# A change to a kernel

A Trainium2 kernel in Tile for eight cores. Each change is traced through the code before it is run; then its result is given, and at the end why.

## The inputs

From the reference program:

~~~python
D_MODEL = 1024
BATCH = 1
SEQ = 1024
DEPTH = 2
CHUNK = 64
N_MIXERS = 2
N_S5 = (DEPTH + 1) // 2
N_GLA = DEPTH // 2
S5_GROUP = 16
S5_GROUPS = D_MODEL // S5_GROUP
S5_STATE = 64
DT_MIN = 1e-3
DT_MAX = 1e-1
GLA_HEADS = 4
GLA_QK = D_MODEL // 2
GLA_DK = GLA_QK // GLA_HEADS
GLA_DV = D_MODEL // GLA_HEADS
GLA_GATE_RANK = 16
GLA_GATE_TAU = 16.0
GLA_IN = 2 * GLA_QK + D_MODEL + GLA_GATE_RANK + D_MODEL
D_FF = 4 * D_MODEL
EPS = 1e-6
kernel_name = "chunk_causal_s5_gla_hybrid"
~~~

The reference program's inputs, by name, type and shape, before any split over the cores:

~~~text
x: bfloat16 [1, 1024, 1024]
c: bfloat16 [1, 1024]
w_ada: bfloat16 [2, 1024, 6144]
b_ada: bfloat16 [2, 6144]
norm_mix: bfloat16 [2, 1024]
norm_mlp: bfloat16 [2, 1024]
s5_a_re: bfloat16 [1, 64, 64]
s5_a_im: bfloat16 [1, 64, 64]
s5_log_dt: bfloat16 [1, 64]
s5_b_re: bfloat16 [1, 64, 64, 16]
s5_b_im: bfloat16 [1, 64, 64, 16]
s5_c_re: bfloat16 [1, 64, 16, 64]
s5_c_im: bfloat16 [1, 64, 16, 64]
s5_d: bfloat16 [1, 1024]
s5_w_glu: bfloat16 [1, 1024, 2048]
gla_w_in: bfloat16 [1, 1024, 3088]
gla_w_gate2: bfloat16 [1, 16, 512]
gla_b_gate: bfloat16 [1, 512]
gla_g_norm: bfloat16 [1, 1024]
gla_w_out: bfloat16 [1, 1024, 1024]
w_ff1: bfloat16 [2, 1024, 4096]
w_ff2: bfloat16 [2, 4096, 1024]
norm_final: bfloat16 [1024]
~~~

## The kernel

This version passes the check below. Parts that the changes do not touch are left out, as marked.

~~~python
import math
from contextlib import ExitStack
import numpy as np
import concourse.bass as bass
import concourse.tile as tile
from concourse import mybir
from concourse.libnrt import PhysicalAddress
from concourse.replica_groups import get_dma_mask_from_physical, logical_to_physical_core_id
from concourse.kernels.custom_comms.mesh import tile_mesh_allgather_device, tile_mesh_alltoall_device
_R8 = ("core_a", "core_b", "hbm")
ALL = [list(range(8))]
BF = mybir.dt.bfloat16
F32 = mybir.dt.float32
ACT = mybir.ActivationFunctionType
OP = mybir.AluOpType
ET = mybir.EngineType
EPS = 1e-6
MAGIC = 12582912.0
TWO_PI = 6.2831845
def input_shard_spec():
    return {
        "s5_a_re": (None, _R8, None),
        "s5_a_im": (None, _R8, None),
        "s5_log_dt": (None, _R8),
        "s5_b_re": (None, _R8, None, None),
        "s5_b_im": (None, _R8, None, None),
        "s5_c_re": (None, _R8, None, None),
        "s5_c_im": (None, _R8, None, None),
        "s5_d": (None, _R8),
    }
def _route(arm, a, b):
    base = arm.logical - arm.logical % 8
    pa = logical_to_physical_core_id(base + a, arm.node_id_4)
    pb = logical_to_physical_core_id(base + b, arm.node_id_4)
    return PhysicalAddress.from_phys(pb, node_id=arm.node_id_4), get_dma_mask_from_physical(pa, pb)
def _const_tables():
# ... lines 37 to 52 left out
    cst = np.concatenate(
        [ident, rep, maskg, np.tile(pw, (128, 1)), np.tile(cidx, (128, 1)), mc, ms], axis=1
# ... lines 55 to 65 left out
def kernel(tc: tile.TileContext, ins: dict, outs: list) -> None:
    nc = tc.nc
    cst_np, pm_np, seg_np = _const_tables()
    CW = cst_np.shape[1]
# ... lines 70 to 80 left out
    ):
        pid = nc.partition_id()
        def W():
            return wp.tile([128, 4096], BF, name="wchunk", tag="W", bufs=12)
        def PA(name="pa"):
            return ps.tile([128, 512], F32, name=name, tag="A", bufs=6)
        def PT(name="pt"):
            return ps.tile([128, 1024], BF, name=name, tag="T", bufs=2)
        KEEP = {"cst", "identb", "pv", "neghalf", "half", "segt", "moda", "xtb", "junkA", "zr", "csb", "modo", "modm", "modo1", "modm1", "moda1", "mods", "nfb", "gnb", "wg2", "wglr", "gate02", "gate05", "ghl0", "ghl1", "rsx"}
        sched.enter_context(tc.manual_schedule(engines={ET.PE, ET.SP, ET.DVE, ET.Activation, ET.Pool}))
        phase = [ctx.enter_context(tc.sbuf_pool(name="s5p", bufs=1))]
        def T(shape, dt, name, tag=None, bufs=1):
            keep = name in KEEP or (name[:2] in ("A_", "rv", "ss", "rs") and name not in ("rsx", "ssx", "rsx1", "sst"))
            return (sb if keep else phase[0]).tile(shape, dt, name=name, tag=tag or name, bufs=bufs)
# ... lines 95 to 101 left out
        BB = T([128, 3, 8, 16], BF, "BB")
        Craw = T([128, 2, 64], BF, "Craw")
        xo = T([128, 8, 128], BF, "xo")
        xtb = T([128, 1024], BF, "xtb")
# ... lines 106 to 108 left out
        def dup(a):
            return a.unsqueeze(1).broadcast_to([8, 2, 64])
# ... lines 111 to 131 left out
        def sync_dep(d, on, why):
            tc.add_manual_dep(
                d.ins, on.ins.name,
                mybir.DependencyInfo(mybir.DependencyClass.Sync, mybir.DependencyReason.DATA),
                reason=why,
            )
        def big_dma(dst, src, hold=None):
            half = dst.shape[1] // 2
            for sl in (slice(0, half), slice(half, 2 * half)):
                d = nc.sync.dma_start(dst[:, sl], src[:, sl])
                if hold is not None:
                    sync_dep(d, hold, "a message goes first")
                    hold = None
                if len(big_dmas) >= 3:
                    sync_dep(d, big_dmas[-3], "bounded loads in flight")
                big_dmas.append(d)
        wada = []
        def load_wada(l, kh, hold=None):
            t = W()
            wada.append(t)
            big_dma(
                t[:, 0:3072].rearrange("p (ko c) -> p ko c", ko=4),
                ins["w_ada"][l, kh * 512 : kh * 512 + 512, bass.ds(pid * 768, 768)].rearrange(
                    "(ko p) c -> p ko c", p=128
                ),
                hold,
            )
        for kh in range(2):
            load_wada(0, kh)
            if kh == 1:
                nc.sync.dma_start(xo[:], xv[:, :, bass.ds(pid * 128, 128)])
        def load_cols(w2d, c0, hold=None):
            t = W()
            big_dma(
                t[:].rearrange("p (ko c) -> p ko c", ko=8),
                w2d[:, bass.ds(c0, 512)].rearrange("(ko p) c -> p ko c", p=128),
                hold,
            )
            return t[:].rearrange("p (ko c) -> p ko c", ko=8)
        def load_rows(w2d, r0):
            t = W()
            big_dma(
                t[:].rearrange("p (ko c) -> p ko c", ko=4),
                w2d[bass.ds(r0, 512), :].rearrange("(ko p) c -> p ko c", p=128),
            )
            return t[:].rearrange("p (ko c) -> p ko c", ko=4)
        nfb = T([128, 1024], BF, "nfb")
        gnb = T([128, 1024], BF, "gnb")
# ... lines 180 to 187 left out
        half = T([128, 1], F32, "half")
        nc.vector.memset(half[:], 0.5)
        E = T([128, 8, 15, 16], BF, "E")
# ... lines 191 to 205 left out
        identb = T([128, 128], BF, "identb")
        nc.vector.tensor_copy(identb[:], ident32)
        junkA = T([128, 1024], BF, "junkA")
        def rstd_of(dst, parts, width):
            v = T([128, width], F32, "rv", bufs=2)
            if len(parts) == 2:
                nc.gpsimd.tensor_scalar(v[:], parts[0], parts[1], EPS, OP.add, OP.add)
            else:
                nc.gpsimd.tensor_scalar(v[:], parts[0], EPS, None, OP.add)
            nc.gpsimd.tensor_tensor(dst, v[:], neghalf[:, 0:width], OP.pow)
# ... lines 216 to 232 left out
        nc.vector.scalar_tensor_tensor(trn[:], ai, 1.0 / (2.0 * math.pi), dt[:], OP.mult, OP.mult)
        def reduce_turns(dst, src, rnd):
            nc.vector.tensor_scalar(rnd, src, MAGIC, MAGIC, OP.add, OP.subtract)
            nc.vector.tensor_tensor(dst, src, rnd, OP.subtract)
# ... lines 237 to 293 left out
        CC = T([128, 2, 8, 16], BF, "CC")
        nc.scalar.copy(CC[:].rearrange("p i g h -> p (i g h)"), ptc[:, 0:256])
        Cn = CC[:, 0]
        pv = T([128, 64], F32, "pv")
# ... lines 298 to 311 left out
        f2 = T([128, 2, 8], F32, "f2")
# ... lines 313 to 325 left out
        )
        def s5_gather(k, dst, own):
            n = cs5.remote_dma_broadcast_einops(dst, own, remote_sem=cs5.sems[k], repeat="R p f -> S (R p) f")
            cs5.wait_inc(cs5.sems[k], n, acquire=[dst])
        ctr = T(gc, F32, "ctr")
        nc.gpsimd.tensor_tensor(ctr[:], ctn[:], crn[:], OP.subtract)
# ... lines 332 to 336 left out
        V = T([128, 8, 8, 16], BF, "V")
        Wm = T([128, 8, 8, 16], BF, "Wm")
        hb = [128, 4, 8, 16]
        def outer(eng, L, p0, M_, hf, name):
            gs = slice(hf * 4, hf * 4 + 4)
            o = T(hb, BF, name, bufs=2)
            eng.tensor_tensor(
                o[:], L[:, gs, p0 : p0 + 8].unsqueeze(3).broadcast_to(hb), M_[:, gs, :].unsqueeze(2).broadcast_to(hb), OP.mult
            )
            return o
# ... lines 347 to 401 left out
        def e_half(hf):
            gs = slice(hf * 4, hf * 4 + 4)
            for g in range(hf * 4, hf * 4 + 4):
                nc.tensor.transpose(ptev[:, g], E[:, g, 0:8, :].rearrange("p j h -> p (j h)"), identb[:])
            nc.scalar.copy(ETt[:, gs, 0:128], ptev[:, gs])
        def e_neg(hf):
            gs = slice(hf * 4, hf * 4 + 4)
            nc.vector.tensor_scalar(ETt[:, gs, 128:192], ptev[:, gs, 0:64], -1.0, None, OP.mult)
# ... lines 410 to 416 left out
        def vec(l, v):
            return mv[:, l, v * 8 : v * 8 + 8]
        Asc = {}
        def make_scales(l):
            for nm, v, base in (("mix", 1, 8), ("mlp", 4, 24)):
                a = T([128, 8], F32, "A_%s%d" % (nm, l))
                nc.vector.scalar_tensor_tensor(
                    a[:], vec(l, v), 1.0, pv[:, base + 8 * l : base + 8 * l + 8], OP.add, OP.mult
                )
                Asc[nm, l] = a
        own = T([128, 2, 8], F32, "own")
# ... lines 428 to 442 left out
        def gate_split(l):
            g2 = mv[:, l].rearrange("p (v k) -> p v k", v=6)[:, 2::3, :]
            hl = T([128, 2, 2, 8], BF, "ghl%d" % l)
            nc.vector.tensor_copy(hl[:, 0], g2)
            nc.vector.tensor_tensor(hl[:, 1], g2, hl[:, 0], OP.subtract)
            ghl[l] = hl
        def gate_mm(l, v):
            for n in range(2):
                pg = PA("gate_ps")
                for k in range(4):
                    kb = n * 4 + k
                    for i in range(2):
                        nc.tensor.matmul(
                            pg[:, k * 128 : k * 128 + 128],
                            ghl[l][:, i, v // 3, kb : kb + 1].broadcast_to([128, 128]), identb[:],
                            start=(i == 0), stop=(i == 1),
                        )
                gps[l, v, n] = pg
        def gate_out(l, v, scale=1.0):
            gt = T([128, 1024], F32, "gate%d%d" % (l, v))
            for n in range(2):
                nc.scalar.mul(gt[:, n * 512 : n * 512 + 512], gps[l, v, n][:], scale)
            gates[l, v] = gt
# ... lines 466 to 469 left out
        def usrc(g):
            return (ptu if g % 2 == 0 else ptu2)[:, g * 128 : g * 128 + 128]
# ... lines 472 to 486 left out
        M = T([128, 8, 128], BF, "M")
# ... lines 488 to 501 left out
        def m_out(hf, pm):
            nc.scalar.copy(M[:, hf * 4 : hf * 4 + 4, :].rearrange("p g c -> p (g c)"), pm[:])
        pms = [m_half(0), m_half(1)]
        Dd = T([128, 8, 128], BF, "Dd")
        for hf in range(2):
# ... lines 507 to 509 left out
            if hf == 0:
                nc.gpsimd.tensor_tensor(
                    Dd[:], ident32.unsqueeze(1).broadcast_to(gc), gsd[:, 2, :].unsqueeze(2).broadcast_to(gc), OP.mult
                )
        def w_half(hf):
            pwm = PA("wm_ps")
            gs = slice(hf * 4, hf * 4 + 4)
            nc.tensor.matmul(pwm[:], swp[:], V[:, gs].rearrange("p g t h -> p (g t h)"), start=True, stop=True)
            nc.scalar.copy(Wm[:, gs].rearrange("p g t h -> p (g t h)"), pwm[:])
        z = T([128, 8, 128], BF, "z")
        zin = T([128, 8, 128], BF, "zin")
# ... lines 521 to 523 left out
        for hf in range(2):
            pw1, pw2 = PA("w_ps"), PA("w2_ps")
            pws.append((pw1, pw2))
            for gg in range(4):
                g = hf * 4 + gg
                nc.tensor.matmul(pw1[:, gg * 128 : gg * 128 + 128], ETt[:, g, 0:128], u[:, g, :], start=True, stop=True)
                nc.tensor.matmul(pw2[:, gg * 128 : gg * 128 + 128], ETt[:, g, 64:192], u[:, g, :], start=True, stop=True)
        for hf in range(2):
            m_out(hf, pms[hf])
        pmod1 = mod_gemv(1)
        def rotate_in(hf):
            gs = slice(hf * 4, hf * 4 + 4)
            p1, p2 = (p[:].rearrange("p (g c) -> p g c", g=4) for p in pws[hf])
            nc.vector.tensor_tensor(zin[:, gs, :], p1, cosT[:, gs, :], OP.mult)
            nc.vector.tensor_tensor(zi2[:, gs, :], p2, sinT[:, gs, :], OP.mult)
            nc.vector.tensor_tensor(zin[:, gs, :], zin[:, gs, :], zi2[:, gs, :], OP.add)
        def scan_out(hf, eng):
            gs = slice(hf * 4, hf * 4 + 4)
            for g in range(hf * 4, hf * 4 + 4):
                nc.vector.tensor_tensor_scan(
                    z[:, g, :], mag[:, g, 15:16].broadcast_to([128, 128]), zin[:, g, :], 0.0, OP.mult, OP.add
                )
            eng.tensor_tensor(zc[:, gs, 1:129], z[:, gs, :], cosT[:, gs, :], OP.mult)
            eng.tensor_tensor(zs[:, gs, 1:129], z[:, gs, :], sinT[:, gs, :], OP.mult)
        def y_out(hf):
            py = PA("y_ps")
            for gg in range(4):
                g = hf * 4 + gg
                o = py[:, gg * 128 : gg * 128 + 128]
                nc.tensor.matmul(o, u[:, g, :], Dd[:, g, :], start=True, stop=False)
                nc.tensor.matmul(o, u[:, g, :], M[:, g, :], start=False, stop=False)
                nc.tensor.matmul(o, zc[:, g, 0:128], V[:, g].rearrange("p t h -> p (t h)"), start=False, stop=False)
                nc.tensor.matmul(o, zs[:, g, 0:128], Wm[:, g].rearrange("p t h -> p (t h)"), start=False, stop=True)
            return nc.scalar.activation(
                zt[:, :, hf * 4 : hf * 4 + 4, :].rearrange("p t g h -> p g t h"),
# ... lines 559 to 563 left out
        modo1 = T([128, 6], F32, "modo1")
        nc.vector.tensor_tensor(modo1[:], pmod1[:, 0:12:2], pv[:, 58:64], OP.add)
        nc.vector.tensor_tensor(modo1[:], pmod1[:, 1:12:2], modo1[:], OP.add)
        w_half(0)
# ... lines 568 to 574 left out
        make_scales(0)
        n_a2a = cs5.remote_dma_broadcast_einops(
            zr[:], zt[:].rearrange("p t g h -> p (t g h)"), remote_sem=cs5.sems[2], rearrange="R (S c) f -> S (R c) f"
        )
        cs5.wait_inc(cs5.sems[2], n_a2a, acquire=[zr[:]])
        pmt1 = PA("modT_ps")
        nc.tensor.transpose(pmt1[0:6, 0:128], modo1[:], ident32)
# ... lines 582 to 585 left out
        s5_gather(3, moda1[:], modm1[:])
        cblock.close()
        ctx.close()
        phase[0] = ctx.enter_context(tc.sbuf_pool(name="late", bufs=1, reuse_waits="tile"))
        h4 = [128, 4, 128]
        smask = T(h4, F32, "smask")
        nc.gpsimd.memset(smask[:], 1.0)
        nc.gpsimd.memset(smask[:, :, 0:1], 0.0)
        gbuf = T([128, 8192], BF, "gbuf", tag="oa")
        gcur = [0]
        def carve(shape, name):
            n = int(np.prod(shape[1:]))
            v = gbuf[:, gcur[0] : gcur[0] + n]
            gcur[0] += n
            if len(shape) == 3:
                v = v.rearrange("p (a b) -> p a b", a=shape[1])
            elif len(shape) == 4:
                v = v.rearrange("p (a b c) -> p a b c", a=shape[1], b=shape[2])
            return v
        scT = carve([128, 4, 128], "scT")
        nc.gpsimd.memset(scT[64:128, :, 0:64], 0.0)
        hTp = T([128, 8, 128], BF, "hTp")
        ypart = T([128, 2, 512], F32, "ypart", tag="os_")
        yrecv = T([128, 2, 512], F32, "yrecv")
        cm0 = cblock.enter_context(tc.collective(replica_groups=ALL, shared_outs=[hTp[:], yrecv[:]], sems=3))
        hoff = (pid % 2) * 2048
        zT = T([128, 8, 16, 8], BF, "zT")
        for hf in range(2):
            ptz = PT("z_ps")
            for t in range(4):
                o = (hf * 4 + t) * 128
                nc.tensor.transpose(ptz[:, t * 128 : t * 128 + 128], zr[:, o : o + 128], identb[:])
            zsrc = ptz[:, 0:512].rearrange("p (t r c) -> p r c t", t=4, r=8)
            zdst = zT[:, :, :, hf * 4 : hf * 4 + 4]
            if hf == 0:
                nc.vector.tensor_copy(zdst, zsrc)
            else:
                nc.scalar.copy(zdst, zsrc)
        PIECES = ((0, 512), (512, 256), (768, 256))
        xr = T([128, 1024], F32, "xr")
        wglu = ins["s5_w_glu"][0]
        zk = [zT[:, k].rearrange("p c t -> p (c t)") for k in range(8)]
        ssq = T([128, 4], F32, "ssq", bufs=2)
        def square_piece(i, ss):
            o, w = PIECES[i]
            nc.scalar.activation(
                junkA[:, o : o + w], xr[:, o : o + w], ACT.Square, scale=1.0 / 32.0, accum_out=ss[:, i : i + 1]
            )
        def glu_out(i, sg, pvl):
            o, w = PIECES[i]
            nc.vector.tensor_tensor(sg, sg, pvl, OP.mult)
            nc.vector.tensor_tensor(xr[:, o : o + w], sg, xtb[:, o : o + w], OP.add)
        def layer1_vectors():
            pmo1 = PA("mods_ps")
            nc.tensor.transpose(pmo1[:, 0:48], moda1[:], ident32[0:48, 0:48])
            nc.vector.tensor_copy(mods[:, 1], pmo1[:, 0:48].rearrange("p (r b) -> p r b", r=8))
            make_scales(1)
            gate_split(1)
        sgs = []
        for n in range(2):
            ns = slice(n * 512, n * 512 + 512)
            wg = load_cols(wglu, 1024 + n * 512, None)
            wv = load_cols(wglu, n * 512, gelu_out if n == 1 else None)
            pgt = PA("glu_g")
            for k in range(8):
                nc.tensor.matmul(pgt[:], zk[k], wg[:, k, :], start=(k == 0), stop=(k == 7))
            th = T([128, 512], F32, "glu_th", tag="f0", bufs=2)
            nc.scalar.activation(th[:], pgt[:], ACT.Tanh, scale=0.5)
            sg = T([128, 512], F32, "glu_sg", tag="f1", bufs=2)
            if n == 0:
                nc.vector.scalar_tensor_tensor(sg[:], th[:], 1.0, gates[0, 2][:, ns], OP.add, OP.mult)
                pvl = PA("glu_v")
                for k in range(8):
                    nc.tensor.matmul(pvl[:], zk[k], wv[:, k, :], start=(k == 0), stop=(k == 7))
                glu_out(0, sg[:], pvl[:])
            else:
                nc.vector.scalar_tensor_tensor(sg[:], th[:], 1.0, gates[0, 2][:, ns], OP.add, OP.mult)
                layer1_vectors()
                square_piece(0, ssq)
                for i in (1, 2):
                    o = PIECES[i][0] - 512
# ... lines 667 to 669 left out
                    glu_out(i, sg[:, o : o + 256], pvl[:, 0:256])
                    square_piece(i, ssq)
        nc.sync.dma_start(wglr[:], ins["gla_w_in"][0, :, 2048:2064].rearrange("(ko p) c -> p ko c", p=128))
        nc.sync.dma_start(wg2[:], ins["gla_w_gate2"][0])
        nc.sync.dma_start(segt[:], seg_d[:, :])
        nc.sync.dma_start(gnb[:], ins["gla_g_norm"][0:1, :].broadcast_to([128, 1024]))
        nc.sync.dma_start(nfb[:], ins["norm_final"][:].unsqueeze(0).broadcast_to([128, 1024]))
        segb = T([128, 128], BF, "segb")
        nc.gpsimd.tensor_copy(segb[:], seg)
        nc.gpsimd.tensor_scalar(gnb[:], gnb[:], 0.5, None, OP.mult)
        def rstd_of_row(ss, tag):
            s01 = T([128, 1], F32, "s01", bufs=2)
            v = T([128, 1], F32, "rv1", bufs=2)
            rs = T([128, 1], F32, "rs_row", bufs=2)
            nc.vector.tensor_scalar(s01[:], ss[:, 0:1], ss[:, 1:2], EPS, OP.add, OP.add)
            nc.vector.tensor_tensor(v[:], ss[:, 2:3], s01[:], OP.add)
            nc.gpsimd.tensor_tensor(rs[:], v[:], neghalf[:, 0:1], OP.pow)
            return rs
        KO = (0, 5, 1, 6, 2, 7, 3, 4)
        def norm_T(l, nm, vsh, ss, gate=None):
            rs = rstd_of_row(ss, "%s%d" % (nm, l))
            if gate is not None:
                gate_mm(*gate)
            hn = T([128, 640], BF, "hn")
            hn2 = T([128, 384], BF, "hn2")
            nc.vector.tensor_scalar(hn[:], xr[:, 0:640], rs[:], None, OP.mult)
            nc.scalar.mul(hn2[:], xr[:, 640:1024], rs[:])
            pts = [PT("h_ps"), PT("h_ps2")]
            for k in range(8):
                hk = hn[:, k * 128 : k * 128 + 128] if k < 5 else hn2[:, k * 128 - 640 : k * 128 - 512]
                nc.tensor.transpose(pts[k // 5][:, k * 128 : k * 128 + 128], hk, identb[:])
            hT = T([128, 8, 128], BF, "hT", bufs=2)
            A = Asc[nm, l]
            sh = vec(l, vsh)
            for k in range(8):
                src = pts[k // 5][:, k * 128 : k * 128 + 128]
                if k < 5:
                    nc.vector.tensor_scalar(hT[:, k, :], src, A[:, k : k + 1], sh[:, k : k + 1], OP.mult, OP.add)
                else:
                    nc.scalar.activation(hT[:, k, :], src, ACT.Identity, scale=A[:, k : k + 1], bias=sh[:, k : k + 1])
            if gate is not None:
                gate_out(*gate)
            return hT
        def residual_piece(py, i, gate, ss):
            o, w = PIECES[i]
            tt = T([128, 512], F32, "res_t", tag="f2", bufs=2)
            nc.vector.tensor_tensor(tt[:, 0:w], py, gate[:, o : o + w], OP.mult)
            nc.vector.tensor_tensor(xr[:, o : o + w], xr[:, o : o + w], tt[:, 0:w], OP.add)
            square_piece(i, ss)
        def mlp(l, ss, gate=None, holds={}):
            hT = norm_T(l, "mlp", 3, ss, gate)
            w1 = ins["w_ff1"][l]
            w2 = ins["w_ff2"][l]
            aT = T([128, 32, 128], BF, "aT")
            for m in range(8):
                w1c = load_cols(w1, m * 512, holds.get(m))
                pa = PA("ff1")
                for mi in range(4):
                    for i, ko in enumerate(KO):
                        nc.tensor.matmul(
                            pa[:, mi * 128 : mi * 128 + 128], w1c[:, ko, mi * 128 : mi * 128 + 128], hT[:, ko, :],
                            start=(i == 0), stop=(i == 7),
                        )
                rl = T([128, 512], F32, "relu", bufs=2)
                nc.scalar.activation(rl[:], pa[:], ACT.Relu)
                nc.vector.tensor_tensor(
                    aT[:, m * 4 : m * 4 + 4, :].rearrange("p a b -> p (a b)"), rl[:], rl[:], OP.mult
                )
            py = [PA("ff2")[:, 0:w] for _, w in PIECES]
            w2c = [load_rows(w2, kc * 512) for kc in range(8)]
            def mm(kk, i):
                o, w = PIECES[i]
                nc.tensor.matmul(
                    py[i], aT[:, kk, :], w2c[kk // 4][:, kk % 4, o : o + w], start=(kk == 0), stop=(kk == 31)
                )
            for kk in range(24):
                for i in range(3):
                    mm(kk, i)
            ss2 = T([128, 4], F32, "ssq", bufs=2)
            for i in range(3):
                for kk in range(24, 32):
                    mm(kk, i)
                residual_piece(py[i], i, gates[l, 5], ss2)
            return ss2
        def send(dst, own, sem, to_rank, acquire=True):
            for arm in tc.SwitchCoreId([ET.Pool], n=128):
                me = arm.logical % 8
                to, mask = _route(arm, me, to_rank(me))
                cm0.remote_dma(dst, own, remote_sem=sem, pid=to.pnc, routing_id=to.rid, dma_engine_mask=mask)
                back = _route(arm, to_rank(me), me)[1]
                cm0.wait_inc(sem, back.bit_count(), acquire=[dst])
        def mlp_pair(l, ss, gate, hold):
            hT = norm_T(l, "mlp", 3, ss, gate)
            send(hTp[:], hT[:], cm0.sems[0], lambda r: r ^ 1)
            w1c = [load_cols(ins["w_ff1"][l], hoff + m * 512, hold if m == 0 else None) for m in range(4)]
            w2c = [load_rows(ins["w_ff2"][l], hoff + m * 512) for m in range(4)]
            aT = T([128, 2, 16, 128], BF, "aT")
            for b, h in enumerate((hT, hTp)):
                for m in range(4):
                    pa = PA("ff1")
                    for mi in range(4):
                        for i, ko in enumerate(KO):
                            nc.tensor.matmul(
                                pa[:, mi * 128 : mi * 128 + 128], w1c[m][:, ko, mi * 128 : mi * 128 + 128], h[:, ko, :],
                                start=(i == 0), stop=(i == 7),
                            )
                    rl = T([128, 512], F32, "relu", bufs=2)
                    nc.scalar.activation(rl[:], pa[:], ACT.Relu)
                    nc.vector.tensor_tensor(
                        aT[:, b, m * 4 : m * 4 + 4, :].rearrange("p a b -> p (a b)"), rl[:], rl[:], OP.mult
                    )
            for n in range(2):
                pp = PA("ff2p")
                for kk in range(16):
                    nc.tensor.matmul(
                        pp[:], aT[:, 1, kk, :], w2c[kk // 4][:, kk % 4, n * 512 : n * 512 + 512],
                        start=(kk == 0), stop=(kk == 15),
                    )
                nc.scalar.copy(ypart[:, n, :], pp[:])
                send(yrecv[:, n, :], ypart[:, n, :], cm0.sems[1 + n], lambda r: r ^ 1)
            ss2 = T([128, 4], F32, "ssq", bufs=2)
            for i, (o, w) in enumerate(PIECES):
                py = PA("ff2")[:, 0:w]
                for kk in range(16):
                    nc.tensor.matmul(
                        py, aT[:, 0, kk, :], w2c[kk // 4][:, kk % 4, o : o + w], start=(kk == 0), stop=(kk == 15)
                    )
                if i < 2:
                    cs = slice(i * 512, i * 512 + 512)
                    tt = T([128, 512], F32, "res_t", tag="f2", bufs=2)
                    nc.vector.tensor_tensor(tt[:], yrecv[:, i, :], gates[l, 5][:, cs], OP.mult)
                    nc.vector.tensor_tensor(xr[:, cs], xr[:, cs], tt[:], OP.add)
                residual_piece(py, i, gates[l, 5], ss2)
            return ss2
        ssq = mlp_pair(0, ssq, (1, 2), None)
        cblock.close()
        win = ins["gla_w_in"][0]
        hT = norm_T(1, "mix", 0, ssq, (1, 5))
        pgl = ps.tile([128, 512], F32, name="glr_ps", tag="T", bufs=2)
        for i, ko in enumerate(KO):
            nc.tensor.matmul(pgl[0:16, 0:128], wglr[:, ko, :], hT[:, ko, :], start=(i == 0), stop=(i == 7))
        glrT = T([16, 128], BF, "glrT")
        nc.vector.tensor_copy(glrT[:], pgl[0:16, 0:128])
        def heads_T(p, w, heads):
            for h in heads:
                for ko in range(8):
                    nc.tensor.matmul(
                        p[:, h * 128 : h * 128 + 128], w[:, ko, h * 128 : h * 128 + 128], hT[:, ko, :],
                        start=(ko == 0), stop=(ko == 7),
                    )
        def tok_proj(p, c0, hold=None):
            w = load_cols(win, c0, hold)
            for ko in range(8):
                nc.tensor.matmul(p[:], hT[:, ko, :], w[:, ko, :], start=(ko == 0), stop=(ko == 7))
        wk = load_cols(win, 512)
        pk = PA("k_ps")
        pga = ps.tile([128, 512], F32, name="gate_pre", tag="T", bufs=2)
        for h in range(4):
            nc.tensor.matmul(pga[:, h * 128 : h * 128 + 128], wg2[:, h * 128 : h * 128 + 128], glrT[:], start=True, stop=True)
        zg = T(h4, F32, "zg", tag="f0", bufs=2)
        nc.vector.tensor_tensor(
            zg[:], pga[:].rearrange("p (h t) -> p h t", h=4), pv[:, 48:52].unsqueeze(2).broadcast_to(h4), OP.add
        )
        za = T(h4, F32, "za", tag="f1", bufs=2)
        zb = T(h4, F32, "zb", tag="f2", bufs=2)
        nc.scalar.activation(za[:], zg[:], ACT.Tanh, scale=0.5)
        nc.vector.scalar_tensor_tensor(zb[:], za[:], -1.0, za[:], OP.mult, OP.max)
        lnv = T(h4, F32, "lnv", tag="f1", bufs=2)
        nc.scalar.activation(lnv[:], zb[:], ACT.Ln, scale=0.5, bias=half[:])
        la = T(h4, F32, "la", tag="f2", bufs=2)
        nc.vector.scalar_tensor_tensor(la[:], zg[:], 0.0, lnv[:], OP.min, OP.add)
        gcs = T(h4, F32, "gcs", tag="f0", bufs=2)
        nc.vector.tensor_tensor_scan(
            gcs[:].rearrange("p h t -> p (h t)"), smask[:].rearrange("p h t -> p (h t)"),
            la[:].rearrange("p h t -> p (h t)"), 0.0, OP.mult, OP.add,
        )
        kx = T(h4, F32, "kx", tag="f1", bufs=2)
        nc.vector.tensor_tensor(kx[:], gcs[:, :, 127:128].broadcast_to(h4), gcs[:], OP.subtract)
        gtm = T([128, 4], F32, "gtm")
        nc.vector.tensor_copy(gtm[:], gcs[:, :, 127])
        kd = T(h4, BF, "kd")
        nc.scalar.activation(kd[:], kx[:], ACT.Exp, scale=1.0 / 16.0)
        kx0 = T([128, 4, 64], F32, "kx0")
        nc.vector.tensor_tensor(kx0[:], gcs[:, :, 63:64].broadcast_to([128, 4, 64]), gcs[:, :, 0:64], OP.subtract)
        gtr = T([128, 4], F32, "gtr")
        tile_mesh_alltoall_device(tc, gtr[:], gtm[:], "R (S c) f -> S (R c) f", replica_groups=ALL, stream="decay")
        heads_T(pk, wk, range(4))
        vb = carve([128, 1024], "vb")
        pvv = [PA("v_ps") for _ in range(2)]
        for n in range(2):
            tok_proj(pvv[n], 1024 + n * 512)
        nc.scalar.copy(vb[:, 0:512], pvv[0][:])
        pk4 = pk[:].rearrange("p (h t) -> p h t", h=4)
        kT2 = carve(h4, "kT2")
        nc.vector.tensor_tensor(kT2[:], pk4, kd[:], OP.mult)
        nc.scalar.copy(vb[:, 512:1024], pvv[1][:])
        kd0 = T([128, 4, 64], BF, "kd0")
        nc.scalar.activation(kd0[:], kx0[:], ACT.Exp, scale=1.0 / 16.0)
        ptk = PT("kt_ps")
        for h in range(4):
            nc.tensor.transpose(ptk[:, h * 128 : h * 128 + 128], kT2[:, h], identb[:])
        ktok = carve([128, 4, 128], "ktok")
        nc.vector.tensor_copy(ktok[:].rearrange("p h d -> p (h d)"), ptk[:, 0:512])
        xg = T(h4, F32, "xg", tag="f2", bufs=2)
        nc.vector.tensor_tensor(
            xg[:], seg.unsqueeze(1).broadcast_to(h4), gtr[:].unsqueeze(2).broadcast_to(h4), OP.mult
        )
        qT = carve(h4, "qT")
        kvm = carve([128, 1024], "kvm")
        pkv = [PA("kv_ps") for _ in range(2)]
        for h in range(4):
            nc.tensor.matmul(
                pkv[h // 2][:, (h % 2) * 256 : (h % 2) * 256 + 256], ktok[:, h, :], vb[:, h * 256 : h * 256 + 256],
                start=True, stop=True,
            )
        pdg = PA("dg_ps")
        nc.tensor.matmul(pdg[:], segT, xg[:].rearrange("p h t -> p (h t)"), start=True, stop=True)
        pq = PA("q_ps")
        heads_T(pq, load_cols(win, 0), range(4))
        nc.scalar.copy(kvm[:, 0:512], pkv[0][:])
        kv_out = nc.vector.tensor_copy(kvm[:, 512:1024], pkv[1][:])
        kT0 = T([128, 4, 64], BF, "kT0")
        nc.vector.tensor_tensor(kT0[:], pk4[:, :, 0:64], kd0[:], OP.mult)
        kvr = T([128, 1024], BF, "kvr")
        tile_mesh_alltoall_device(tc, kvr[:], kvm[:], "R (S c) f -> S (R c) f", replica_groups=ALL)
        wx = T(h4, BF, "wx")
        nc.scalar.activation(wx[:].rearrange("p h t -> p (h t)"), pdg[:], ACT.Exp, scale=1.0 / 16.0)
        nc.vector.tensor_tensor(wx[:], wx[:], segb[:].unsqueeze(1).broadcast_to(h4), OP.mult)
        nc.scalar.mul(qT[:].rearrange("p h t -> p (h t)"), pq[:], 128.0 ** -0.5)
        dd = T([128, 4, 2], F32, "dd")
        nc.scalar.activation(dd[:], gcs[:, :, 63:128:64], ACT.Exp, scale=1.0 / 16.0)
        srg = carve([128, 1024], "srg")
        ths = []
        def r_out(n, prr):
            th = T([128, 512], F32, "glu_th", tag="f0", bufs=2)
            nc.scalar.activation(th[:], prr[:], ACT.Tanh, scale=0.5)
            nc.vector.scalar_tensor_tensor(th[:], th[:], 1.0, prr[:], OP.add, OP.mult)
            nc.vector.tensor_tensor(srg[:, n * 512 : n * 512 + 512], th[:], gnb[:, n * 512 : n * 512 + 512], OP.mult)
        psc = PA("sc_ps")
        for h in range(4):
            o = h * 128
            nc.tensor.matmul(psc[0:64, o : o + 64], kT0[:, h, :], qT[:, h, 0:64], start=True, stop=True)
            nc.tensor.matmul(psc[:, o + 64 : o + 128], kT2[:, h, :], qT[:, h, 64:128], start=True, stop=True)
        pscv = psc[:].rearrange("p (h t) -> p h t", h=4)
        nc.vector.tensor_copy(scT[0:64, :, :], pscv[0:64])
        nc.vector.tensor_copy(scT[64:128, :, 64:128], pscv[64:128, :, 64:128])
        ppx = [PA("px_ps") for _ in range(2)]
        for h in range(4):
            nc.tensor.matmul(
                ppx[h // 2][:, (h % 2) * 256 : (h % 2) * 256 + 256], wx[:, h, :], kvr[:, h * 256 : h * 256 + 256],
                start=True, stop=True,
            )
        pst = carve([128, 1024], "pst")
        nc.scalar.copy(pst[:, 0:512], ppx[0][:])
        st_out = nc.vector.tensor_copy(pst[:, 512:1024], ppx[1][:])
        sst = T([128, 1024], BF, "sst")
        tile_mesh_alltoall_device(tc, sst[:], pst[:], "R (S c) f -> S (R c) f", replica_groups=ALL)
        prr = [PA("r_ps"), PA("r_ps")]
        tok_proj(prr[0], 2064)
        tok_proj(prr[1], 2064 + 512)
        qd = carve([128, 4, 2, 64], "qd")
        nc.vector.tensor_tensor(
            qd[:], qT[:].rearrange("p h (c t) -> p h c t", c=2), dd[:].unsqueeze(3).broadcast_to([128, 4, 2, 64]), OP.mult
        )
        r_out(0, prr[0])
        r_out(1, prr[1])
        og = carve([128, 1024], "og")
        pos = [PA("o_ps") for _ in range(4)]
        for h in range(4):
            nc.tensor.matmul(pos[h][:, 0:256], scT[:, h, :], vb[:, h * 256 : h * 256 + 256], start=True, stop=False)
        for h in (0, 2, 1, 3):
            nc.tensor.matmul(
                pos[h][:, 0:256], qd[:, h].rearrange("p c t -> p (c t)"), sst[:, h * 256 : h * 256 + 256],
                start=False, stop=True,
            )
        ss4 = T([128, 4], F32, "ss4")
        rs4 = T([128, 4], F32, "rs4")
        os_ = T([128, 4, 256], F32, "os_")
        for h in (0, 1, 2, 3):
            nc.scalar.activation(
                junkA[:, 0:256], pos[h][:, 0:256], ACT.Square, scale=1.0 / 16.0, accum_out=ss4[:, h : h + 1]
            )
        for h in (2, 3, 0, 1):
            nc.vector.tensor_tensor(os_[:, h], pos[h][:, 0:256], srg[:, h * 256 : h * 256 + 256], OP.mult)
        for hp in range(2):
            rstd_of(rs4[:, 2 * hp : 2 * hp + 2], [ss4[:, 2 * hp : 2 * hp + 2]], 2)
        ogT = T([128, 8, 128], BF, "hT", tag="hT", bufs=2)
        wout = ins["gla_w_out"][0]
        wos = [load_cols(wout, 0), load_cols(wout, 512)]
        pyo = [PA("wout_ps")[:, 0:w] for _, w in PIECES]
        for hp in range(2):
            for h in (2 * hp, 2 * hp + 1):
                nc.vector.tensor_scalar(og[:, h * 256 : h * 256 + 256], os_[:, h], rs4[:, h : h + 1], None, OP.mult)
            pto = PT("og_ps")
            for k in range(4 * hp, 4 * hp + 4):
                nc.tensor.transpose(pto[:, (k % 4) * 128 : (k % 4) * 128 + 128], og[:, k * 128 : k * 128 + 128], identb[:])
            dst = ogT[:, 4 * hp : 4 * hp + 4, :].rearrange("p k t -> p (k t)")
            nc.scalar.copy(dst, pto[:, 0:512])
        ssq = T([128, 4], F32, "ssq", bufs=2)
        for i, (o, w) in enumerate(PIECES):
            oo = o % 512
            for k in range(8):
                nc.tensor.matmul(pyo[i], ogT[:, k, :], wos[o // 512][:, k, oo : oo + w], start=(k == 0), stop=(k == 7))
            residual_piece(pyo[i], i, gates[1, 2], ssq)
        ssq = mlp(1, ssq, None, {2: kv_out, 3: st_out})
        rs = rstd_of_row(ssq, "fin")
        NP = 4
        on = T([128, NP, 1024 // NP], BF, "on")
        oa = T([128, NP, 7, 1024 // NP], BF, "oa", tag="oa")
        onf = on[:].rearrange("p n f -> p (n f)")
        for n in range(NP):
            ns = slice(n * 1024 // NP, (n + 1) * 1024 // NP)
            nc.vector.scalar_tensor_tensor(onf[:, ns], xr[:, ns], rs[:], nfb[:, ns], OP.mult, OP.mult)
        outv = out[0, 128:1024, :].rearrange("(r p) (n f) -> p n r f", p=128, n=NP)
        with tc.collective(replica_groups=ALL, shared_outs=[oa[:]], sems=NP) as cc:
            for arm in tc.SwitchCoreId([ET.Pool, ET.SP], n=128):
                me = arm.logical % 8
                if me > 0:
                    to, mask = _route(arm, me, 0)
                    for n in range(NP):
                        cc.remote_dma(
                            oa[:, n, me - 1, :], on[:, n, :], remote_sem=cc.sems[n],
                            pid=to.pnc, routing_id=to.rid, dma_engine_mask=mask,
                        )
                else:
                    cc.wait_entry_barrier(synchronizes=[oa[:]])
                    total = sum(_route(arm, r, 0)[1].bit_count() for r in range(1, 8))
                    nc.sync.dma_start(out[0, 0:128, :], onf)
                    for n in range(NP):
                        cc.wait_inc(cc.sems[n], total, acquire=[oa[:, n]])
                        nc.sync.dma_start(outv[:, n], oa[:, n])
~~~

## The check

Each version is built for the chip and then run in the instruction-level simulator with its race detector on. The run must end, and the outputs must be finite and agree with the reference within bounds. A version can fail by a data race, a semaphore race, a deadlock, NaN or inf, wrong values, a read of memory that it has not written, or a refusal by the build. The simulator fills memory that was never written with NaN and refuses most reads of bytes that still belong to an earlier tile. Tile gives a tile its slot at its first write; tiles of one tag take their slots in the order in which the code first writes them, while other ready work may be reordered; a deadlock over slots is found when the kernel is built.

## Change 1, to the kernel above

~~~diff
--- before.py
+++ after.py
@@ -677,19 +677,27 @@
         segb = T([128, 128], BF, "segb")
         nc.gpsimd.tensor_copy(segb[:], seg)
         nc.gpsimd.tensor_scalar(gnb[:], gnb[:], 0.5, None, OP.mult)
-        def rstd_of_row(ss, tag):
+        def rstd_of_row(ss, tag, beside=None):
             s01 = T([128, 1], F32, "s01", bufs=2)
             v = T([128, 1], F32, "rv1", bufs=2)
             rs = T([128, 1], F32, "rs_row", bufs=2)
             nc.vector.tensor_scalar(s01[:], ss[:, 0:1], ss[:, 1:2], EPS, OP.add, OP.add)
             nc.vector.tensor_tensor(v[:], ss[:, 2:3], s01[:], OP.add)
             nc.gpsimd.tensor_tensor(rs[:], v[:], neghalf[:, 0:1], OP.pow)
+            if beside is not None:
+                beside()
             return rs
         KO = (0, 5, 1, 6, 2, 7, 3, 4)
-        def norm_T(l, nm, vsh, ss, gate=None):
+        def warm(n):
+            pw_ = PA("warm_ps")
+            for _ in range(n):
+                nc.tensor.matmul(pw_[:], identb[:], xtb[:, 0:512], start=True, stop=True)
+        def norm_T(l, nm, vsh, ss, gate=None, busy=0):
             rs = rstd_of_row(ss, "%s%d" % (nm, l))
             if gate is not None:
                 gate_mm(*gate)
+            if busy:
+                warm(busy)
             hn = T([128, 640], BF, "hn")
             hn2 = T([128, 384], BF, "hn2")
             nc.vector.tensor_scalar(hn[:], xr[:, 0:640], rs[:], None, OP.mult)
@@ -717,7 +725,7 @@
             nc.vector.tensor_tensor(xr[:, o : o + w], xr[:, o : o + w], tt[:, 0:w], OP.add)
             square_piece(i, ss)
         def mlp(l, ss, gate=None, holds={}):
-            hT = norm_T(l, "mlp", 3, ss, gate)
+            hT = norm_T(l, "mlp", 3, ss, gate, 8)
             w1 = ins["w_ff1"][l]
             w2 = ins["w_ff2"][l]
             aT = T([128, 32, 128], BF, "aT")
@@ -759,7 +767,7 @@
                 back = _route(arm, to_rank(me), me)[1]
                 cm0.wait_inc(sem, back.bit_count(), acquire=[dst])
         def mlp_pair(l, ss, gate, hold):
-            hT = norm_T(l, "mlp", 3, ss, gate)
+            hT = norm_T(l, "mlp", 3, ss, gate, 4)
             send(hTp[:], hT[:], cm0.sems[0], lambda r: r ^ 1)
             w1c = [load_cols(ins["w_ff1"][l], hoff + m * 512, hold if m == 0 else None) for m in range(4)]
             w2c = [load_rows(ins["w_ff2"][l], hoff + m * 512) for m in range(4)]
@@ -804,10 +812,16 @@
         ssq = mlp_pair(0, ssq, (1, 2), None)
         cblock.close()
         win = ins["gla_w_in"][0]
-        hT = norm_T(1, "mix", 0, ssq, (1, 5))
+        gtr = T([128, 4], F32, "gtr")
+        kvr = T([128, 1024], BF, "kvr")
+        sst = T([128, 1024], BF, "sst")
+        cg = cblock.enter_context(tc.collective(replica_groups=ALL, shared_outs=[gtr[:], kvr[:], sst[:]], sems=3))
+        hT = norm_T(1, "mix", 0, ssq, (1, 5), 4)
+        warm(3)
         pgl = ps.tile([128, 512], F32, name="glr_ps", tag="T", bufs=2)
         for i, ko in enumerate(KO):
             nc.tensor.matmul(pgl[0:16, 0:128], wglr[:, ko, :], hT[:, ko, :], start=(i == 0), stop=(i == 7))
+        nc.scalar.preload_act_table_set("natural_log_exp_and_others")
         glrT = T([16, 128], BF, "glrT")
         nc.vector.tensor_copy(glrT[:], pgl[0:16, 0:128])
         def heads_T(p, w, heads):
@@ -817,8 +831,8 @@
                         p[:, h * 128 : h * 128 + 128], w[:, ko, h * 128 : h * 128 + 128], hT[:, ko, :],
                         start=(ko == 0), stop=(ko == 7),
                     )
-        def tok_proj(p, c0, hold=None):
-            w = load_cols(win, c0, hold)
+        def tok_proj(p, c0):
+            w = load_cols(win, c0)
             for ko in range(8):
                 nc.tensor.matmul(p[:], hT[:, ko, :], w[:, ko, :], start=(ko == 0), stop=(ko == 7))
         wk = load_cols(win, 512)
@@ -826,23 +840,29 @@
         pga = ps.tile([128, 512], F32, name="gate_pre", tag="T", bufs=2)
         for h in range(4):
             nc.tensor.matmul(pga[:, h * 128 : h * 128 + 128], wg2[:, h * 128 : h * 128 + 128], glrT[:], start=True, stop=True)
+        pga4 = pga[:].rearrange("p (h t) -> p h t", h=4)
         zg = T(h4, F32, "zg", tag="f0", bufs=2)
-        nc.vector.tensor_tensor(
-            zg[:], pga[:].rearrange("p (h t) -> p h t", h=4), pv[:, 48:52].unsqueeze(2).broadcast_to(h4), OP.add
-        )
         za = T(h4, F32, "za", tag="f1", bufs=2)
-        zb = T(h4, F32, "zb", tag="f2", bufs=2)
-        nc.scalar.activation(za[:], zg[:], ACT.Tanh, scale=0.5)
-        nc.vector.scalar_tensor_tensor(zb[:], za[:], -1.0, za[:], OP.mult, OP.max)
         lnv = T(h4, F32, "lnv", tag="f1", bufs=2)
-        nc.scalar.activation(lnv[:], zb[:], ACT.Ln, scale=0.5, bias=half[:])
         la = T(h4, F32, "la", tag="f2", bufs=2)
-        nc.vector.scalar_tensor_tensor(la[:], zg[:], 0.0, lnv[:], OP.min, OP.add)
         gcs = T(h4, F32, "gcs", tag="f0", bufs=2)
-        nc.vector.tensor_tensor_scan(
-            gcs[:].rearrange("p h t -> p (h t)"), smask[:].rearrange("p h t -> p (h t)"),
-            la[:].rearrange("p h t -> p (h t)"), 0.0, OP.mult, OP.add,
-        )
+        h2 = [128, 2, 128]
+        for hp in range(2):
+            hs = slice(2 * hp, 2 * hp + 2)
+            nc.vector.tensor_tensor(
+                zg[:, hs], pga4[:, hs], pv[:, 48 + 2 * hp : 50 + 2 * hp].unsqueeze(2).broadcast_to(h2), OP.add
+            )
+            nc.vector.scalar_tensor_tensor(za[:, hs], zg[:, hs], -1.0, zg[:, hs], OP.mult, OP.min)
+            nc.scalar.activation(za[:, hs], za[:, hs], ACT.Exp)
+            nc.scalar.activation(lnv[:, hs], za[:, hs], ACT.Ln, bias=1.0)
+        nc.scalar.preload_act_table_set("exp_and_others")
+        for hp in range(2):
+            hs = slice(2 * hp, 2 * hp + 2)
+            nc.vector.scalar_tensor_tensor(la[:, hs], zg[:, hs], 0.0, lnv[:, hs], OP.min, OP.subtract)
+            nc.vector.tensor_tensor_scan(
+                gcs[:, hs].rearrange("p h t -> p (h t)"), smask[:, hs].rearrange("p h t -> p (h t)"),
+                la[:, hs].rearrange("p h t -> p (h t)"), 0.0, OP.mult, OP.add,
+            )
         kx = T(h4, F32, "kx", tag="f1", bufs=2)
         nc.vector.tensor_tensor(kx[:], gcs[:, :, 127:128].broadcast_to(h4), gcs[:], OP.subtract)
         gtm = T([128, 4], F32, "gtm")
@@ -851,13 +871,18 @@
         nc.scalar.activation(kd[:], kx[:], ACT.Exp, scale=1.0 / 16.0)
         kx0 = T([128, 4, 64], F32, "kx0")
         nc.vector.tensor_tensor(kx0[:], gcs[:, :, 63:64].broadcast_to([128, 4, 64]), gcs[:, :, 0:64], OP.subtract)
-        gtr = T([128, 4], F32, "gtr")
-        tile_mesh_alltoall_device(tc, gtr[:], gtm[:], "R (S c) f -> S (R c) f", replica_groups=ALL, stream="decay")
+        def gla_send(k, dst, own):
+            n = cg.remote_dma_broadcast_einops(dst, own, remote_sem=cg.sems[k], rearrange="R (S c) f -> S (R c) f")
+            cg.wait_inc(cg.sems[k], n, acquire=[dst])
+        gla_send(0, gtr[:], gtm[:])
         heads_T(pk, wk, range(4))
         vb = carve([128, 1024], "vb")
         pvv = [PA("v_ps") for _ in range(2)]
         for n in range(2):
             tok_proj(pvv[n], 1024 + n * 512)
+        pq = PA("q_ps")
+        wq = load_cols(win, 0)
+        heads_T(pq, wq, range(2))
         nc.scalar.copy(vb[:, 0:512], pvv[0][:])
         pk4 = pk[:].rearrange("p (h t) -> p h t", h=4)
         kT2 = carve(h4, "kT2")
@@ -868,13 +893,17 @@
         ptk = PT("kt_ps")
         for h in range(4):
             nc.tensor.transpose(ptk[:, h * 128 : h * 128 + 128], kT2[:, h], identb[:])
+        kT0 = T([128, 4, 64], BF, "kT0")
         ktok = carve([128, 4, 128], "ktok")
         nc.vector.tensor_copy(ktok[:].rearrange("p h d -> p (h d)"), ptk[:, 0:512])
+        nc.vector.tensor_tensor(kT0[:], pk4[:, :, 0:64], kd0[:], OP.mult)
         xg = T(h4, F32, "xg", tag="f2", bufs=2)
         nc.vector.tensor_tensor(
             xg[:], seg.unsqueeze(1).broadcast_to(h4), gtr[:].unsqueeze(2).broadcast_to(h4), OP.mult
         )
+        heads_T(pq, wq, range(2, 4))
         qT = carve(h4, "qT")
+        nc.scalar.mul(qT[:].rearrange("p h t -> p (h t)"), pq[:], 128.0 ** -0.5)
         kvm = carve([128, 1024], "kvm")
         pkv = [PA("kv_ps") for _ in range(2)]
         for h in range(4):
@@ -882,37 +911,24 @@
                 pkv[h // 2][:, (h % 2) * 256 : (h % 2) * 256 + 256], ktok[:, h, :], vb[:, h * 256 : h * 256 + 256],
                 start=True, stop=True,
             )
+        nc.scalar.copy(kvm[:, 0:512], pkv[0][:])
+        kv_out = nc.vector.tensor_copy(kvm[:, 512:1024], pkv[1][:])
+        gla_send(1, kvr[:], kvm[:])
         pdg = PA("dg_ps")
         nc.tensor.matmul(pdg[:], segT, xg[:].rearrange("p h t -> p (h t)"), start=True, stop=True)
-        pq = PA("q_ps")
-        heads_T(pq, load_cols(win, 0), range(4))
-        nc.scalar.copy(kvm[:, 0:512], pkv[0][:])
-        kv_out = nc.vector.tensor_copy(kvm[:, 512:1024], pkv[1][:])
-        kT0 = T([128, 4, 64], BF, "kT0")
-        nc.vector.tensor_tensor(kT0[:], pk4[:, :, 0:64], kd0[:], OP.mult)
-        kvr = T([128, 1024], BF, "kvr")
-        tile_mesh_alltoall_device(tc, kvr[:], kvm[:], "R (S c) f -> S (R c) f", replica_groups=ALL)
         wx = T(h4, BF, "wx")
         nc.scalar.activation(wx[:].rearrange("p h t -> p (h t)"), pdg[:], ACT.Exp, scale=1.0 / 16.0)
         nc.vector.tensor_tensor(wx[:], wx[:], segb[:].unsqueeze(1).broadcast_to(h4), OP.mult)
-        nc.scalar.mul(qT[:].rearrange("p h t -> p (h t)"), pq[:], 128.0 ** -0.5)
         dd = T([128, 4, 2], F32, "dd")
         nc.scalar.activation(dd[:], gcs[:, :, 63:128:64], ACT.Exp, scale=1.0 / 16.0)
-        srg = carve([128, 1024], "srg")
-        ths = []
-        def r_out(n, prr):
-            th = T([128, 512], F32, "glu_th", tag="f0", bufs=2)
-            nc.scalar.activation(th[:], prr[:], ACT.Tanh, scale=0.5)
-            nc.vector.scalar_tensor_tensor(th[:], th[:], 1.0, prr[:], OP.add, OP.mult)
-            nc.vector.tensor_tensor(srg[:, n * 512 : n * 512 + 512], th[:], gnb[:, n * 512 : n * 512 + 512], OP.mult)
+        prr = [PA("r_ps"), None]
+        tok_proj(prr[0], 2064)
         psc = PA("sc_ps")
         for h in range(4):
             o = h * 128
             nc.tensor.matmul(psc[0:64, o : o + 64], kT0[:, h, :], qT[:, h, 0:64], start=True, stop=True)
             nc.tensor.matmul(psc[:, o + 64 : o + 128], kT2[:, h, :], qT[:, h, 64:128], start=True, stop=True)
         pscv = psc[:].rearrange("p (h t) -> p h t", h=4)
-        nc.vector.tensor_copy(scT[0:64, :, :], pscv[0:64])
-        nc.vector.tensor_copy(scT[64:128, :, 64:128], pscv[64:128, :, 64:128])
         ppx = [PA("px_ps") for _ in range(2)]
         for h in range(4):
             nc.tensor.matmul(
@@ -922,10 +938,16 @@
         pst = carve([128, 1024], "pst")
         nc.scalar.copy(pst[:, 0:512], ppx[0][:])
         st_out = nc.vector.tensor_copy(pst[:, 512:1024], ppx[1][:])
-        sst = T([128, 1024], BF, "sst")
-        tile_mesh_alltoall_device(tc, sst[:], pst[:], "R (S c) f -> S (R c) f", replica_groups=ALL)
-        prr = [PA("r_ps"), PA("r_ps")]
-        tok_proj(prr[0], 2064)
+        gla_send(2, sst[:], pst[:])
+        nc.vector.tensor_copy(scT[0:64, :, :], pscv[0:64])
+        nc.vector.tensor_copy(scT[64:128, :, 64:128], pscv[64:128, :, 64:128])
+        srg = carve([128, 1024], "srg")
+        def r_out(n, prr):
+            th = T([128, 512], F32, "glu_th", tag="f0", bufs=2)
+            nc.scalar.activation(th[:], prr[:], ACT.Tanh, scale=0.5)
+            nc.vector.scalar_tensor_tensor(th[:], th[:], 1.0, prr[:], OP.add, OP.mult)
+            nc.vector.tensor_tensor(srg[:, n * 512 : n * 512 + 512], th[:], gnb[:, n * 512 : n * 512 + 512], OP.mult)
+        prr[1] = PA("r_ps")
         tok_proj(prr[1], 2064 + 512)
         qd = carve([128, 4, 2, 64], "qd")
         nc.vector.tensor_tensor(
@@ -953,6 +975,7 @@
             nc.vector.tensor_tensor(os_[:, h], pos[h][:, 0:256], srg[:, h * 256 : h * 256 + 256], OP.mult)
         for hp in range(2):
             rstd_of(rs4[:, 2 * hp : 2 * hp + 2], [ss4[:, 2 * hp : 2 * hp + 2]], 2)
+        warm(8)
         ogT = T([128, 8, 128], BF, "hT", tag="hT", bufs=2)
         wout = ins["gla_w_out"][0]
         wos = [load_cols(wout, 0), load_cols(wout, 512)]
@@ -971,30 +994,40 @@
             for k in range(8):
                 nc.tensor.matmul(pyo[i], ogT[:, k, :], wos[o // 512][:, k, oo : oo + w], start=(k == 0), stop=(k == 7))
             residual_piece(pyo[i], i, gates[1, 2], ssq)
+        cblock.close()
+        NP = 4
+        oa = T([128, NP, 7, 1024 // NP], BF, "oa", tag="oa")
+        cc = cblock.enter_context(tc.collective(replica_groups=ALL, shared_outs=[oa[:]], sems=NP))
         ssq = mlp(1, ssq, None, {2: kv_out, 3: st_out})
-        rs = rstd_of_row(ssq, "fin")
-        NP = 4
+        xw = T([128, 1024], F32, "xw", tag="os_")
+        def weigh(n):
+            ns = slice(n * 512, n * 512 + 512)
+            nc.vector.tensor_tensor(xw[:, ns], xr[:, ns], nfb[:, ns], OP.mult)
+        weigh(0)
+        rs = rstd_of_row(ssq, "fin", lambda: weigh(1))
         on = T([128, NP, 1024 // NP], BF, "on")
-        oa = T([128, NP, 7, 1024 // NP], BF, "oa", tag="oa")
         onf = on[:].rearrange("p n f -> p (n f)")
         for n in range(NP):
             ns = slice(n * 1024 // NP, (n + 1) * 1024 // NP)
-            nc.vector.scalar_tensor_tensor(onf[:, ns], xr[:, ns], rs[:], nfb[:, ns], OP.mult, OP.mult)
+            if n == NP - 1:
+                nc.scalar.mul(onf[:, ns], xw[:, ns], rs[:])
+            else:
+                nc.vector.tensor_scalar(onf[:, ns], xw[:, ns], rs[:], None, OP.mult)
         outv = out[0, 128:1024, :].rearrange("(r p) (n f) -> p n r f", p=128, n=NP)
-        with tc.collective(replica_groups=ALL, shared_outs=[oa[:]], sems=NP) as cc:
-            for arm in tc.SwitchCoreId([ET.Pool, ET.SP], n=128):
-                me = arm.logical % 8
-                if me > 0:
-                    to, mask = _route(arm, me, 0)
-                    for n in range(NP):
-                        cc.remote_dma(
-                            oa[:, n, me - 1, :], on[:, n, :], remote_sem=cc.sems[n],
-                            pid=to.pnc, routing_id=to.rid, dma_engine_mask=mask,
-                        )
-                else:
-                    cc.wait_entry_barrier(synchronizes=[oa[:]])
-                    total = sum(_route(arm, r, 0)[1].bit_count() for r in range(1, 8))
-                    nc.sync.dma_start(out[0, 0:128, :], onf)
-                    for n in range(NP):
-                        cc.wait_inc(cc.sems[n], total, acquire=[oa[:, n]])
-                        nc.sync.dma_start(outv[:, n], oa[:, n])
+        for arm in tc.SwitchCoreId([ET.Pool, ET.SP], n=128):
+            me = arm.logical % 8
+            if me > 0:
+                to, mask = _route(arm, me, 0)
+                for n in range(NP):
+                    cc.remote_dma(
+                        oa[:, n, me - 1, :], on[:, n, :], remote_sem=cc.sems[n],
+                        pid=to.pnc, routing_id=to.rid, dma_engine_mask=mask,
+                    )
+            else:
+                cc.wait_entry_barrier(synchronizes=[oa[:]])
+                total = sum(_route(arm, r, 0)[1].bit_count() for r in range(1, 8))
+                nc.sync.dma_start(out[0, 0:128, :], onf)
+                for n in range(NP):
+                    cc.wait_inc(cc.sems[n], total, acquire=[oa[:, n]])
+                    nc.sync.dma_start(outv[:, n], oa[:, n])
+        cblock.close()
~~~

### Trace

1. Hunks in order.
   - `rstd_of_row` gains `beside`, and `norm_T` gains `busy`. `warm(n)` writes a new PSUM tile of tag A from `identb` and `xtb`.
   - `mlp` passes 8, `mlp_pair` passes 4.
   - `gtr`, `kvr`, `sst` move up into a collective `cg` with 3 semaphores. `norm_T(1, ...)` passes 4, followed by `warm(3)` and an activation-table preload.
   - `tok_proj` loses `hold`.
   - The gate arithmetic becomes Exp and Ln, in two head pairs (tags f0, f1, f2).
   - Three `tile_mesh_alltoall_device` calls become `gla_send`.
   - `pq`, `qT`, `kT0`, `prr[0]`, the `scT` copies and `srg` move.
   - `warm(8)` precedes the output projection.
   - `cg` closes, and `oa` with `cc` opens before `mlp(1)`.
   - `xw` (tag `os_`) splits the final norm, and the last quarter goes to ScalarE.

2. `warm`: `nc.tensor.matmul(pw_[:], identb[:], xtb[:, 0:512], start=True, stop=True)`. Output is 512 fp32 columns, 2048 bytes, exactly one bank. Is `xtb` filled and alive? It is in KEEP, so it outlives `ctx.close()`, and `glu_out` already consumes columns 0 to 1023. Nothing reads `pw_`, so its slot is free after its last matmul. Each matmul carries `first_mm`, which per the Trainium skill's PSUM page clears bits over that bank only, and the tile owns its bank.

3. Tag A has six slots; could PE stall for ever?
   - In `norm_T`, two `gate_ps` live until `gate_out`, plus one warm tile: 3. The warm tile does not wait on `hT`.
   - GLA: `pk`, two `pvv`, `pq` make 4; two `pkv` make 6.
   - `pdg` is the seventh and needs the slot of a `pvv` or, at the latest, of `pk`. Its readers are `kT2` and `kT0`, and `kT0` now precedes `kv_out` on VectorE, needing only `kd0`. Neither waits on `pdg`, so the slot comes free.
   - `prr[0]` takes a `pvv` slot, emptied by the `vb` copies that `pkv` itself needs.
   - `psc` and `ppx` follow `pq` and `pkv`, whose readers (`qT`, `kvm`) are earlier in their queues.
   - `prr[1]`: live are `prr[0]`, `psc`, two `ppx`, itself: 5.
   - Four `pos` tiles need `psc` and `ppx` emptied, which `scT` and `pst` do before `r_out`; with two `prr` that is 6.
   - `warm(8)` waits for `prr[0]`, read by `r_out(0)`. Then the three `pyo` wait for `prr[1]` and two `pos`, all read by instructions that need no `pyo`. No cycle.

4. Tag T, two slots: `h_ps`, `h_ps2`, `glr_ps`, `gate_pre`, `kt_ps`. `glr_ps` is drained by `glrT`, and `gate_pre` by both `zg` halves. Each reader depends on earlier work only.

5. `pq` is filled in two visits, heads 0 and 1, then 2 and 3 after the `ptk` transposes. Does the second `start` spoil the first pair? Each 128-column group has stopped before the next begins, and `first_mm` clears bits, not data. No later matmul adds into the finished columns. `wq` is held from load to the second visit, one of twelve W slots. SP order wk, v0, v1, wq, r0, r1, wo0, wo1 equals the order PE needs them.

6. Gate values. `za = min(-zg, zg) = -|zg|`; Exp gives a value in (0, 1]; Ln with bias 1.0 gives log(1 + e^-|z|). Then `la = min(zg, 0) - lnv`, the log of the sigmoid. The old form, min(z, 0) + ln(0.5|tanh(z/2)| + 0.5), is the same number. No overflow: the Ln input stays in (1, 2].
   - hp = 0 takes `pv[:, 48:50]`, hp = 1 takes 50:52; shapes are [128, 2, 128].
   - The scan is cut between heads 1 and 2. `smask` is 0 at t = 0 of every head, so the carry is dropped there anyway; starting at 0.0 changes nothing.
   - The Trainium skill allows an immediate bias and names a set holding both exp and ln. The table preload changes timing only by its name; its body is not printed.

7. Tags. f1: `za`, `lnv`, then `kx`, which needs `za` after both Ln; those come earlier on ScalarE. f0: `zg`, `gcs`, then `glu_th`; the first `glu_th` needs `zg`, read last by `la`, and the second needs `gcs`, read last by `dd`, before `r_out` on ScalarE. f2: `la`, `xg` after the `res_t` tiles, each already consumed. Could `la` for hp = 0 run before `lnv` exists? It reads `lnv[:, hs]`, a tracked dependency.

8. `gla_send` in place of the library all-to-all. Every core sends on `cg.sems[k]`, then `cg.wait_inc(cg.sems[k], n, acquire=[dst])`, with a separate k = 0, 1, 2 for `gtr`, `kvr`, `sst`. One increment cannot satisfy another's wait. Could core A wait while B never sends? Send 0 needs only `gtm`; send 1 needs `kvm`, hence on VectorE's queue `xg` and `gtr`, which send 0 supplied; send 2 needs `pst` from `kvr`, which send 1 supplied. All cores go through the same order. The destinations have their own tags and no earlier tile. The names `gtr`, `kvr`, `sst` are bound before `xg`, `ppx` and `pos` read them.

9. The holds `{2: kv_out, 3: st_out}` remain bound: both names are still assigned. They name VectorE instructions that precede any W reader they could block, so the loads wait only on earlier work.

10. `oa` shares its single slot with `gbuf`, and `cc` now opens before `mlp(1)`. Does anything read `gbuf` later? The carves sum to 512+1024+512+512+512+1024+1024+1024+512+1024 = 7680 of 8192. The last reader is the transpose of `og`, ahead of the three `pyo` groups; `mlp` reads none. `kvm` and `pst` are also remote sources, but Tile tracks their reads. A peer's early write to core 0's `oa` must pass the entry barrier of `cc`, with `shared_outs=[oa[:]]`. Pool waits there on `og` transposes, which need `rstd_of` issued earlier on Pool: no cycle.

11. The tail. `xw` is 4096 bytes, as are `os_` and `ypart`; `os_` is last read by the `og` products. `weigh(0)` writes 0:512 and `weigh(1)` 512:1024, both after all residual pieces, before the four 256-column scalings. `nc.scalar.mul(..., rs[:])` has the form already used for `hn2`. The product is xr·nfb·rs, as before. The `with` block's exit is replaced by the final `cblock.close()`. Each of the four semaphores is waited on only by core 0, with the same `total`.

12. `scT[0:64]` and `scT[64:128, :, 64:128]` are still copied from `psc` ahead of `pos`; the zero corner was set at the start. `qT` is scaled before `psc` and `qd`. `srg` is carved later, but before `r_out`.

13. Left unseen are, among other lines, `_const_tables`, `m_half`, `mod_gemv` and part of `y_out`; no step rests on these four. No fault was found. The riskiest access is a peer's write into `oa` over the former `gbuf`; the `cc` entry with `shared_outs=[oa[:]]`, after the last `og` reader, closes it. Some doubt stays over the library's handling of a collective held open across `mlp`. The forecast is that the version passes.

Verdict before the run: it passes the check (chance of passing: 80 in 100).

### Result

The version failed with a semaphore race.

~~~text
concourse.bass_interp.WorkerRaceCondition: Worker process crashed during simulation: 1 (exit code 1), 2 (exit code 1), 5 (exit code 1), 6 (exit code 1), 7 (exit code 1), 8 (exit code 1)
Worker 1 raised bass_rust.SemaphoreRace: core 3 (I-2075) increments semaphore 255:monotonic_255 from 32 to 34 and is ordered neither after Pool (I-891)'s wait for it >= 32 nor after core 0 (I-718) (incremented it to 18), core 5 (I-718) (incremented it to 20), core 2 (I-718) (incremented it to 22), core 3 (I-718) (incremented it to 24), core 6 (I-718) (incremented it to 26), core 4 (I-718) (incremented it to 28), core 7 (I-718) (incremented it to 30), core 1 (I-718) (incremented it to 32), which that wait counted: on hardware it may land first and be what that wait saw instead.
(The other workers' errors are in this exception's `raised`, and on stderr.)
~~~

## Trying a fix

Semaphore 255 counts 2 from each of eight cores per round. The two-core sends of `cm0` cannot give that pattern, so it is most likely the entry count: `cs5` to 16, `cm0` (I-718) to 32, awaited by Pool I-891 before its first send. Core 3's I-2075, from 32 to 34, is then the ready signal of the added `cg = cblock.enter_context(...)`. Between them `cm0` moves data only between `r` and `r ^ 1`, so nothing tells core 3 that worker 1's core has passed its wait or received all eight signals. A repair needs all-core traffic between rounds, or no round there. Declaring `gtr`, `kvr`, `sst` in `cm0`, with six slots, removes the round; `cc` then signals after `sst`, which every peer sends past its own `cm0` wait.

~~~diff
--- before.py
+++ after.py
@@ -608,5 +608,10 @@
         ypart = T([128, 2, 512], F32, "ypart", tag="os_")
         yrecv = T([128, 2, 512], F32, "yrecv")
-        cm0 = cblock.enter_context(tc.collective(replica_groups=ALL, shared_outs=[hTp[:], yrecv[:]], sems=3))
+        gtr = T([128, 4], F32, "gtr")
+        kvr = T([128, 1024], BF, "kvr")
+        sst = T([128, 1024], BF, "sst")
+        cm0 = cblock.enter_context(
+            tc.collective(replica_groups=ALL, shared_outs=[hTp[:], yrecv[:], gtr[:], kvr[:], sst[:]], sems=6)
+        )
         hoff = (pid % 2) * 2048
         zT = T([128, 8, 16, 8], BF, "zT")
@@ -811,10 +816,5 @@
             return ss2
         ssq = mlp_pair(0, ssq, (1, 2), None)
-        cblock.close()
         win = ins["gla_w_in"][0]
-        gtr = T([128, 4], F32, "gtr")
-        kvr = T([128, 1024], BF, "kvr")
-        sst = T([128, 1024], BF, "sst")
-        cg = cblock.enter_context(tc.collective(replica_groups=ALL, shared_outs=[gtr[:], kvr[:], sst[:]], sems=3))
         hT = norm_T(1, "mix", 0, ssq, (1, 5), 4)
         warm(3)
@@ -873,6 +873,6 @@
         nc.vector.tensor_tensor(kx0[:], gcs[:, :, 63:64].broadcast_to([128, 4, 64]), gcs[:, :, 0:64], OP.subtract)
         def gla_send(k, dst, own):
-            n = cg.remote_dma_broadcast_einops(dst, own, remote_sem=cg.sems[k], rearrange="R (S c) f -> S (R c) f")
-            cg.wait_inc(cg.sems[k], n, acquire=[dst])
+            n = cm0.remote_dma_broadcast_einops(dst, own, remote_sem=cm0.sems[3 + k], rearrange="R (S c) f -> S (R c) f")
+            cm0.wait_inc(cm0.sems[3 + k], n, acquire=[dst])
         gla_send(0, gtr[:], gtm[:])
         heads_T(pk, wk, range(4))
~~~

With one entry round for the pair and GLA messages, no ready signal follows traffic that joins only two cores. The signal of `cc` waits for the last `og` reader, hence for `sst` from all eight cores. Tags and sizes are unchanged, so the space total should hold. Risks are a limit on six slots, mixing arm sends with broadcasts in one collective, the earlier claim of `gtr`, `kvr` and `sst` over old tiles, and a later fault not yet reached. They weigh less than the removed race. Chance of passing: 77 in 100.

The patched version passed the check.

The pass supports reading the race as a ready signal of `cg`: the patch cures it by taking that entry round away. The patched version was not run on a chip. That `cs5` took the count to 16 is a guess at left-out lines. "A repair needs all-core traffic between rounds, or no round there" is too narrow: a separate semaphore would do too. Given up are the separate `cg` and the closing of `cm0` before GLA.

## Why change 1 failed

The rule is in the message: a remote increment races with a wait that it could satisfy when it is ordered neither after that wait nor after the increments which the wait counted. Even a ready signal of `cg` that follows core `r`'s exchanges in `mlp_pair` is ordered by them after the entry wait of core `r ^ 1` only, not after the waits of the other six.

Before the change, the decay exchange carried `stream="decay"`. It likely kept its entry signals off the semaphore of `cm0`, and its data may have joined all eight cores before the default-stream exchange of `kvr`; the library's body is not printed.

The message says the increment may land first on hardware; no run on hardware shows it. On a chip nothing printed shows a wrong result, and only the checker objects.

The trace in hindsight. Step 8 went wrong in "One increment cannot satisfy another's wait." Its "a separate k = 0, 1, 2" is true of the data semaphores, but it does not carry that conclusion. The step checked the data semaphores within `cg` and left its entry signals, and the stream they use, unexamined. The patched version keeps three separate data slots, as `cm0.sems[3 + k]`, and drops the extra entry round.

The printed code gave the clue. The removed call for `gtr` carried `stream="decay"`, and the new `tc.collective` carries none. Together with `lambda r: r ^ 1`, that called for a search for what orders all eight cores between `cm0` and `cg`.

Step 8 also left open what `wait_inc` holds; by default it executes nothing itself, and this core's later accesses to the buffers in `acquire=` wait for the count. Its claim of no earlier tile covers tags only: the pool "late" follows `ctx.close()`. The recount of `gbuf` in step 10, 7680 of 8192, stands.

To carry over. When a collective is opened or moved right after a pairwise exchange, check its stream as well as its `sems`: on a shared stream, find what orders every core's entry signal after every other core's earlier entry wait, or after the increments that this wait counted. A removed `stream=` argument is a separation to account for.
